# A change to a kernel

A Trainium2 kernel in raw Bass. Each change is traced through the code before it is run; then its result is given, and at the end why.

## The inputs

From the reference program:

~~~python
D_MODEL = 1024
BATCH = 1
SEQ = 1024
DEPTH = 1
DEC_BATCH = 8
DEC_SEQ = 16
PAST_LEN = 512
CHUNK = 64
Q_BLOCK = 128
MIX_DIM = D_MODEL
SSD_WIDTH = MIX_DIM // 2
SSD_HEADDIM = 64
SSD_HEADS = SSD_WIDTH // SSD_HEADDIM
SSD_GROUPS = 2
SSD_HPG = SSD_HEADS // SSD_GROUPS
SSD_STATE = 128
SSD_CONV = 4
SSD_CHUNK = CHUNK
SSD_CONV_DIM = SSD_WIDTH + 2 * SSD_GROUPS * SSD_STATE
DA_WIDTH = MIX_DIM - SSD_WIDTH
DA_DK = 64
DA_DV = 2 * DA_DK
DA_HEADS = DA_WIDTH // DA_DV
REL_BUCKETS = 32
REL_MAX_DIST = 128
D_FF = ((8 * D_MODEL // 3 + 127) // 128) * 128
FFN_CONV = 3
EPS = 1e-6
IN_DIM = SSD_WIDTH + SSD_CONV_DIM + SSD_HEADS + 3 * DA_WIDTH
SPLITS = [SSD_WIDTH,
          SSD_WIDTH + SSD_CONV_DIM,
          SSD_WIDTH + SSD_CONV_DIM + SSD_HEADS,
          SSD_WIDTH + SSD_CONV_DIM + SSD_HEADS + DA_WIDTH,
          SSD_WIDTH + SSD_CONV_DIM + SSD_HEADS + 2 * DA_WIDTH]
kernel_name = 'hybrid_ssd_diffattn_streaming_encoder_step'
~~~

The reference program's inputs, by name, type and shape:

~~~text
x_prompt: float32 [1, 1024, 1024]
x_sample: float32 [8, 16, 1024]
c_prompt: float32 [1, 1024]
c_sample: float32 [8, 1024]
cache_k: float32 [1, 8, 512, 4, 128]
cache_v: float32 [1, 8, 512, 4, 128]
state_ssm: float32 [1, 8, 8, 64, 128]
state_ssm_conv: float32 [1, 8, 3, 1024]
state_ffn_conv: float32 [1, 8, 2, 5632]
w_ada: float32 [1, 1024, 6144]
b_ada: float32 [1, 6144]
norm_mix_w: float32 [1, 1024]
w_in: float32 [1, 1024, 3080]
ssm_conv_w: float32 [1, 4, 1024]
ssm_conv_b: float32 [1, 1024]
ssm_dt_bias: float32 [1, 8]
ssm_a_log: float32 [1, 8]
ssm_d: float32 [1, 8]
ssm_norm_w: float32 [1, 512]
lambda_q1: float32 [1, 64]
lambda_k1: float32 [1, 64]
lambda_q2: float32 [1, 64]
lambda_k2: float32 [1, 64]
attn_subln_w: float32 [1, 128]
rel_bias: float32 [32, 4]
w_out: float32 [1, 1024, 1024]
norm_ffn_w: float32 [1, 1024]
w_up: float32 [1, 1024, 5632]
ffn_conv_w: float32 [1, 3, 5632]
ffn_conv_b: float32 [1, 5632]
w_down: float32 [1, 2816, 1024]
final_norm_w: float32 [1024]
~~~

## The kernel

This version passes the check below. Parts that the changes do not touch are left out, as marked.

~~~python
from contextlib import ExitStack
import numpy as np
import concourse.bass as bass
from concourse import mybir
F32 = mybir.dt.float32
F32R = mybir.dt.float32r
ALU = mybir.AluOpType
ACT = mybir.ActivationFunctionType
AX = mybir.AxisListType
P = 128
D = 1024
KT = D // P
SEQ, NB, TS, PAST = 1024, 8, 16, 512
T = SEQ + NB * TS
NT = T // P
NPT = SEQ // P
HS, HP, HN = 8, 64, 128
NH, DK, DV = 4, 64, 128
# ... lines 19 to 25 left out
TG = 384
NG = T // TG
XB_W = 3 + SEQ + NB * (TS + 3)
def constants():
# ... lines 30 to 57 left out
    at, cols = 0, {}
    for k, v in c.items():
        cols[k] = (at, at + v.shape[1])
        at += v.shape[1]
    return np.concatenate([np.asarray(v, np.float32) for v in c.values()], 1), cols, onehot[0:32].astype(np.float32)
def build(nc, a, o):
# ... lines 64 to 71 left out
    x2_d = dram("x2_scratch", (T, D))
# ... lines 73 to 75 left out
    def at(name, shape, off, dt=F32):
        n = int(np.prod(shape[1:])) * 4
        assert off + n <= top, (name, off + n - top)
        return nc.alloc_sbuf_tensor_at(name, shape, dt, offset=off)
    def keep(name, shape, dt=F32):
        off = cursor[0]
        cursor[0] = off + (int(np.prod(shape[1:])) * 4 + 31) // 32 * 32
        return at(name, shape, off, dt)
    class Region:
        def __init__(self, off, end):
            self.off, self.end = off, end
        def __call__(self, name, shape, dt=F32):
# ... lines 88 to 90 left out
            return at(name, shape, off, dt)
    CONST = keep("CONST", [P, NCONST])
    def C(name, rows=P, c0=0, c1=None):
        lo, hi = ccols[name]
        return CONST[0:rows, lo + c0:(hi if c1 is None else lo + c1)]
# ... lines 96 to 98 left out
    XSQ = [at(f"x_squares_unread{i}", [P, D], cursor[0] - (i + 1) * D * 4) for i in range(2)]
# ... lines 100 to 113 left out
    SSY = keep("y_squares", [P, 2 * NT])
    HB = keep("head_vectors", [P, 4, HS])
    DT = keep("dt", [P, NT, HS])
    DTA = keep("dt_a", [P, NT, HS])
    dtt_off = cursor[0]
    DTT = keep("dt_tmp", [P, 2, NT, HS])
    sm_off = cursor[0]
    SM = keep("decay_logs", [P, 176])
    L1 = at("row_sum_1", [P, NH * NPT], sm_off)
    EL = at("eps_of_rows", [P, NH * NPT + 1], sm_off + 4 * NH * NPT)
    ESM = keep("decays", [P, 176])
    KEEP_END = cursor[0]
    R1 = cursor[0]
    R2 = R1 + 2 * KT * T * 4
    R3 = R2 + KT * T * 4
    R4 = R3 + 4 * T * 4
    r = Region(xr_off, xr_off + 8192)
    CROW = r("cond_rows", [NCOND, D])
    CROWS = r("cond_silu", [NCOND, D])
    r = Region(R4, R4 + 2 * (XB_W + T) * 4)
# ... lines 134 to 140 left out
    r = Region(R1, R2)
    HH = r("h_hi", [P, KT, T], F32R)
    HL = r("h_lo", [P, KT, T], F32R)
    HALF = KT // 2 * T * 4
    WA = [at(f"w_ada{i}", [P, KT, 512], R1 + off) for i, off in enumerate((2 * HALF, 0, HALF, 3 * HALF))]
    XIN = at("x_T", [P, NT, KT, P], R2)
    XBC = at("xbc_T", [P, 8, T], R2)
    ZT = at("z_T", [P, 4, T], R3)
# ... lines 149 to 151 left out
    GR = at("gate_rows", [NCOND, 2, D], xr_off)
    r = Region(R4, top)
    XRAW = r("conv_in", [P, 2, XB_W])
    CACC = r("conv_acc", [P, 2, T])
# ... lines 156 to 158 left out
    DTROW = r("dt_by_heads", [HS, T])
    CT = r("cond_T", [P, KT, 32])
    BVEC = r("bias_by_distance", [NH, 384])
    TAILR = at("ssm_tail_rows", [27, D], xr_off)
# ... lines 163 to 172 left out
    CD = at("ssd_chunk_decay", [P, NPT, HS], dtt_off)
# ... lines 174 to 178 left out
    QT = r("q_T", [P, NH, T])
    KTT = r("k_T", [P, NH, T])
    r = Region(R4, top)
    VTOK = r("v_rows", [P, NT, 512])
    tmpa_off = r.off
    TMPA = r("kv_tmp_a", [P, T])
    BH = at("bias_hi", [P, NH, 256], tmpa_off, F32R)
    BL = at("bias_lo", [P, NH, 256], xr_off + 4096, F32R)
    BIASS = at("bias_sample", [P, 144], tmpa_off + 4096)
    TMPB = at("kv_tmp_b", [P, T], xr_off)
    brev_off = tmpa_off + 4096 + 576
    BREV3 = at("bias_flipped_a", [P, 3, 256], brev_off)
    BREV1 = at("bias_flipped_b", [P, 256], xr_off + 4608)
    BREVS = at("bias_flipped_sample", [P, 144], xr_off + 4608 + 1024)
    r = Region(R1, R2)
# ... lines 194 to 198 left out
    VC = [r("v_cache_a", [P, 4, 512]), at("v_cache_b", [P, 4, 512], R2)]
    OT = r("o_T", [P, NH, T])
    ATB = [r("attn_T_a", [P, D])]
    IDR = r("ident_r", [P, P], F32R)
    BIASP = at("bias_prompt", [P, NH, 256], R1)
    ATB.append(at("attn_T_b", [P, D], xr_off))
    KTS = at("k_cache_T", [P, 2, NH, 512], R1)
# ... lines 206 to 209 left out
    OB = r("o_rows_s", [P, P])
    r = Region(xr_off, xr_off + 8192)
    PX = r("probs_new", [P, NB, P])
    r = Region(xr_off + 4096, xr_off + 8192)
    QBD = r("q_blocks", [P, NH, NB, 32])
# ... lines 215 to 222 stand in the diff
    XA = r("x_new", [P, 3, D])
    GMS = r("gate_sample", [P, D])
    XT_ = r("x_tmp", [P, 2, 512])
    GMP = r("gate_prompt", [P, D])
    XM = [[XR[:, 0, :], XR[:, 1, :], X0C[:, :]]] + [[XA[:, jj, :] for jj in range(3)]] * 2
    FROW = at("ffn_conv_rows", [20, 2 * DFF], R4)
# ... lines 229 to 244 left out
    SQJ = at("squares_unread", [P, D], ff - 4 * TG * 4)
# ... lines 246 to 256 left out
    N2R = [[at(f"h2_raw{i}", [P, KT, P], off)
# ... lines 258 to 268 left out
    FROWS = at("ffn_tail_rows", [18, 2 * DFF], h2b)
    ctx = ExitStack()
    with ctx:
        PS = ctx.enter_context(nc.psum_tensor("PS", [P, 8, 512], F32))
        sems = {}
        def sem(name):
            if name not in sems:
                sems[name] = ctx.enter_context(nc.semaphore(name))
            return sems[name]
        count = {}
        def step(e, ins, name):
            count[name] = count.get(name, 0) + 1
            ins.then_inc(sem(name), 1)
            e.wait_ge(sem(name), count[name])
        def mark(ins, name):
            count[name] = count.get(name, 0) + 1
            ins.then_inc(sem(name), 1)
# ... lines 286 to 292 stand in the diff
            return sem(of), ONCE[of].index(name) + 1
        def again(e, name):
            e.wait_ge(sem(name), count[name])
        PHASES = ["ssd", "proj_qkv", "attn_prompt", "attn_sample", "ffn"]
# ... lines 297 to 318 left out
        IN_ORDER = [(n, g) for g in range(NG) for n in range(2)] + [(n, g) for n in range(2, 24) for g in range(NG)]
        def in_done(n):
            return max(q for q, (m, _) in enumerate(IN_ORDER) if m == n) + 1
        def unit_used(n):
            if n < N_OUT0:
                return sem("proj"), in_done(n)
            if n < N_FFN0:
                return sem("out_used"), n - N_OUT0 + 1
# ... lines 327 to 332 left out
        def cols_unit(w, c0):
            return w[0, :, c0:c0 + P].rearrange("(k p) n -> p k n", p=P)
# ... lines 335 to 338 left out
        for c0 in IN_COLS:
            units.append(cols_unit(a["w_in"], c0))
        N_OUT0 = len(units)
# ... lines 342 to 367 left out
        MOD_ACT = [[(g, k) for g in range(NG) for k in HALVES[0]],
# ... lines 369 to 372 left out
        MOD_LO = [[i for i, (g, _) in enumerate(sum(MOD_DVE, [])) if g == group][-1] + 1 for group in range(NG)]
        MOD_LO[2] += 1
        SUMMED = [MIXED.index(("d", 0, FT - 1)), MIXED.index(("d", 0, 2 * FT - 1))]
        SQUARES_AT = {SUMMED[gg] + 2 + jj: (gg, jj) for gg in range(2) for jj in range(3)}
# ... lines 377 to 382 stand in the diff
        def score_bank(i, m):
            return 2 * m if i >= 4 else 4 + m
        PIECES = [sum(1 + (TILE_ORDER[u % NPT] >= 4) for u in range(t)) for t in range(NH * NPT + 1)]
        @block.sync
        def _(sp):
# ... lines 388 to 412 left out
            def pair_in(i):
                if i >= 2:
                    sp.wait_ge(sem("ada_used"), 4 + i - 1)
                c0 = LATE_SECTIONS[i // 4] * D
                for t in range(2):
                    k = 2 * (i % 4) + t
                    sp.dma_start(UA[2 * (i % 2) + t][:, :], a["w_ada"][0, k * P:(k + 1) * P, c0:c0 + D])\
# ... lines 420 to 434 left out
        def _(pe):
            ident = C("ident")
            def turn(out, src, rows=P):
                return pe.transpose(out, src, C("ident", rows, 0, rows))
            pe.wait_ge(sem("cond_in"), 48)
            pe.wait_ge(*once("cond_silu"))
# ... lines 441 to 459 left out
            def ada_sum(c):
# ... lines 461 to 463 left out
                for k in range(4):
                    mm = pe.matmul(PS[:, 6 + c % 2, k * NCOND:(k + 1) * NCOND], MR[:, c % 2, k * P:(k + 1) * P],
                                   C("cond_sum"), start=True, stop=True)
# ... lines 467 to 476 left out
            for j in range(NT):
                x_turn(j)
                if j == 5:
                    pe.wait_ge(*once("cond_T"))
# ... lines 481 to 483 left out
            pe.wait_ge(sem("xT_dve"), NT)
            pe.wait_ge(sem("xT_act"), NT)
# ... lines 486 to 518 left out
            def late_sum(s):
                pe.wait_ge(sem("ada_row"), 4 + s + 1)
                pe.wait_ge(sem("ada_sum_out"), 4 + s)
                if s < 2:
                    for half in range(2):
                        mm = pe.matmul(PS[0:NCOND, 4 + half, :], C(f"cond_sum{half}"), MRL[:, :], start=True, stop=True)
                else:
                    for k in range(KT):
                        mm = pe.matmul(PS[:, 6, k * NCOND:(k + 1) * NCOND], MRL[:, (k % 4) * P:(k % 4 + 1) * P],
                                       C(f"cond_sum{k // 4}"), start=True, stop=True)
# ... lines 529 to 567 left out
            pe.wait_ge(*once("dt_by_heads"))
# ... lines 569 to 576 left out
            pe.wait_ge(*once("dta"))
# ... lines 578 to 586 left out
            def ssd_in(j):
                cols = slice(j * P, (j + 1) * P)
# ... lines 589 to 592 left out
                else:
                    pe.wait_ge(sem("proj_out"), 36)
                    pe.wait_ge(sem("xbc_silu"), 8)
                    pe.wait_ge(*once("tail_rows"))
                    pe.wait_ge(*once("sums_out"))
# ... lines 598 to 614 left out
            def ssd_out(j):
                cols = slice(j * P, (j + 1) * P)
# ... lines 617 to 642 left out
            pe.wait_ge(*once("state_rows"))
            ssd_in(NPT)
            def h0_turn(pr):
                pe.wait_ge(sem(f"h0_in{pr}"), 16)
                if pr == 0:
                    pe.wait_ge(sem("ssd_m"), NT)
                    pe.wait_ge(sem("z_rows"), NT)
# ... lines 650 to 655 left out
            for pr in range(4):
# ... lines 657 to 666 left out
                if pr == 0:
                    pe.wait_ge(sem("xde"), NT)
                    pe.wait_ge(sem("seg_exp"), NT)
# ... lines 670 to 682 left out
            pe.wait_ge(sem("bc_rows"), NT)
            pe.wait_ge(sem("h_new"), 4)
            def kv_turn(i):
# ... lines 686 to 689 left out
                for j in range(NT):
                    mm = turn(PS[:, 4 + j // 3, (j % 3) * P:(j % 3 + 1) * P], src[:, j * P:(j + 1) * P])
                mm.then_inc(sem("kv_turned"), 1)
            def yn_turn(j):
# ... lines 694 to 696 left out
                for k in range(4):
                    mm = turn(PS[:, 3 + 4 * (j % 2), k * P:(k + 1) * P], ZT[:, k, j * P:(j + 1) * P])
# ... lines 699 to 709 left out
            for h in range(NH):
                pe.matmul(PS[:, 6 + h // 2, (h % 2) * 256:(h % 2 + 1) * 256], C("flip"),
                          BREV3[:, h, :] if h < 3 else BREV1[:, :], start=True, stop=True)
            pe.matmul(PS[:, 5, 0:144], C("flip16"), BREVS[:, :], start=True, stop=True)\
# ... lines 714 to 716 left out
            def scores(s):
                h, i = blocks[s]
                W = (i + 1) * P
# ... lines 720 to 723 left out
                for c0 in range(0, W, 512):
                    c1 = min(W, c0 + 512)
                    for m in range(2):
                        pe.matmul(PS[:, S[m] + c0 // 512, 0:c1 - c0], QT[m * DK:(m + 1) * DK, h, i * P:(i + 1) * P],
                                  KTT[m * DK:(m + 1) * DK, h, c0:c1], start=True, stop=c1 <= lo)
                if s == 0:
                    pe.wait_ge(*once("bias_ready"))
# ... lines 731 to 745 left out
            def attn_values(t):
# ... lines 747 to 750 left out
                for k in range(i + 1):
                    mm = pe.matmul(PS[:, 7, 0:P], VTOK[:, k, h * DV:(h + 1) * DV],
# ... lines 753 to 793 left out
            pe.wait_ge(*once("q_blocks"))
# ... lines 795 to 811 left out
            pe.wait_ge(sem("attn_s"), NB)
            turn(PS[:, 6, 320:448], OB[:, :]).then_inc(sem("attn_s_T"), 1)
            phase_end(pe, "attn_sample")
            def o_sum(i):
# ... lines 816 to 839 stand in the diff
                                pe.wait_ge(sem("mix_out"), 6 * (g - 1) + 2 * jj + half + 1)
                            lhs = slice((3 * g + jj) * P, (3 * g + jj + 1) * P)
                            ws = slice(half * 512, (half + 1) * 512)
                            out = PS[:, 2 * jj + half, :]
                            pe.matmul(out, YH[:, f, lhs], WH[n % 3][:, ws], start=(f == 0), stop=False)
                            pe.matmul(out, YH[:, f, lhs], WL[n % 3][:, ws], start=False, stop=False)
                            mm = pe.matmul(out, YL[:, f, lhs], WH[n % 3][:, ws], start=False, stop=(f == KT - 1))
                            if f == KT - 1 and 2 * jj + half < 5:
# ... lines 848 to 854 stand in the diff
                                      FROW[:, c * P:(c + 1) * P], 20)
                        mm.then_inc(sem("pe_once"), 1)
                    if g == 2 and f in OUT_NORM_AT:
                        turn_tile(OUT_NORM_AT.index(f))
# ... lines 859 to 886 left out
            for s, (kind, grp, i) in enumerate(MIXED):
                n = N_MIXED + s
                weights_ready(pe, n)
                if kind == "u":
                    if i == 0:
                        pe.wait_ge(sem("h_lo"), NT)
# ... lines 893 to 896 left out
                gg, f = divmod(i, FT)
# ... lines 898 to 901 left out
                for jj in range(3):
                    for half in range(2):
                        if f == 0 and gg >= 1:
                            pe.wait_ge(sem("down_out"), 6 * (gg - 1) + 2 * jj + half + 1)
                        lhs = slice(jj * P, (jj + 1) * P)
                        ws = slice(half * 512, (half + 1) * 512)
# ... lines 908 to 928 left out
        def _(ve):
# ... lines 930 to 934 left out
            ve.wait_ge(*once("cond_turned"))
# ... lines 936 to 944 left out
            def setup_cols():
# ... lines 946 to 950 left out
                ve.wait_ge(*once("setup_turned"))
# ... lines 952 to 973 left out
            def modulate(blocks):
                for g, k in blocks:
                    n = 3 if g < 2 else 2
                    cols = slice(g * TG, g * TG + n * P)
                    x = XIN[:, 3 * g:3 * g + n, k, :]
                    hi = HH[:, k, cols].bitcast(F32).rearrange("p (j n) -> p j n", j=n)
                    lo = HL[:, k, cols].rearrange("p (j n) -> p j n", j=n)
                    ve.wait_ge(sem("mod_hi"), MOD_HI[g, k])
                    if g == 2:
                        mark(ve.tensor_tensor(lo, x, hi, ALU.subtract), "mod_lo")
                        continue
                    ch(ve.scalar_tensor_tensor(out=x, in0=x, scalar=AM[:, k, 0:1], in1=hi, op0=ALU.mult, op1=ALU.subtract))
# ... lines 986 to 994 left out
            for j in range(6, NT):
# ... lines 996 to 1087 left out
            ve.wait_ge(*once("dt_raw"))
            out(ve.tensor_copy(DTROW[:, :].rearrange("p (g n) -> p g n", g=NG), PS[0:HS, 4:7, 0:TG]), "dve_once")
            ve.wait_ge(*once("dt_turned"))
# ... lines 1091 to 1095 left out
            ve.wait_ge(*once("dt_ln"))
# ... lines 1097 to 1107 left out
            ve.wait_ge(*once("sums"))
            out(ve.tensor_copy(SM[:, :], PS[:, 7, 0:176]), "dve_once")
            ve.wait_ge(*once("tails_turned"))
            ve.wait_ge(sem("gates_out"), 32)
            out(ve.tensor_copy(TAILR[:, :].rearrange("p (a n) -> p a n", a=2), PS[0:27, 4:6, :]), "dve_once")
            ve.wait_ge(*once("decays"))
# ... lines 1114 to 1134 left out
            def ssd_tile_out(j):
# ... lines 1136 to 1155 left out
                out(ve.tensor_tensor(ZT[:, :, j * P:(j + 1) * P], YX[:, :].rearrange("p (k n) -> p k n", k=4),
                                     ZT[:, :, j * P:(j + 1) * P], ALU.mult), "ssd_y")
# ... lines 1158 to 1164 left out
            ve.wait_ge(*once("state_turned"))
# ... lines 1166 to 1173 left out
            for pr in range(4):
                if pr % 2 == 0:
                    if pr:
                        ve.wait_ge(sem("h_add"), pr)
                    out(ve.tensor_tensor(SEG[:, 1, :, :], BC2[0][:, pr // 2, :].unsqueeze(1).to_broadcast([P, NB, P]),
                                         C("inblk").unsqueeze(2).to_broadcast([P, NB, P]), ALU.mult), "b_blocks")
# ... lines 1180 to 1187 left out
                again(ve, "dve_step")
                out(ve.tensor_tensor(H0[pr], H0[pr], PS[:, 3:5, :].rearrange("p b n -> p (b n)"), ALU.add), "h_new")
            ve.wait_ge(sem("ssd_out"), NT)
            ve.wait_ge(*once("yo_rows"))
# ... lines 1192 to 1194 left out
            def y_rows(j):
                for g in range(2):
                    y = ZT[:, 2 * g:2 * g + 2, j * P:(j + 1) * P]
                    mark(ve.tensor_scalar(y, y, SSY[:, 2 * j + g:2 * j + g + 1], None, ALU.mult),
                         "dve_step" if g == 0 else "yn")
            def y_cols(j):
                ve.wait_ge(sem("yn_turned"), j + 1)
                mark(ve.tensor_tensor(ZT[:, :, j * P:(j + 1) * P], PS[:, 3 + 4 * (j % 2), :].rearrange("p (k n) -> p k n", k=4),
                                      VCOL[:, 16:20].unsqueeze(2).to_broadcast([P, 4, P]), ALU.mult), "y_cols")
            ve.wait_ge(*once("ssy_sd"))
            ch(ve.reciprocal(SSY[:, :], SSY[:, :]))
            y_rows(0)
            for j in range(NT):
                if j + 1 < NT:
# ... lines 1209 to 1225 left out
            ve.wait_ge(*once("bias_turned"))
            mark(ve.tensor_copy(BIASP[:, 0:2, :], PS[:, 6, :].rearrange("p (h n) -> p h n", h=2)), "dve_step")
            mark(ve.tensor_copy(IDR[:, :], C("ident")), "dve_step")
            mark(ve.tensor_copy(BIASS[:, :], PS[:, 5, 0:144]), "dve_step")
            ch(ve.tensor_copy(BIASP[:, 2:4, :], PS[:, 7, :].rearrange("p (h n) -> p h n", h=2)))
            ch(ve.tensor_tensor(BIASP[:, :, P:2 * P], BIASP[:, :, P:2 * P],
                                C("future").unsqueeze(1).to_broadcast([P, NH, P]), ALU.add))
            ch(ve.tensor_copy(BH[:, :, :], BIASP[:, :, :]))
            out(ve.tensor_tensor(BL[:, :, :], BIASP[:, :, :], BH[:, :, :].bitcast(F32), ALU.subtract), "dve_once")
# ... lines 1235 to 1248 left out
            for s in range(NBK + 1):
                if s < NBK:
                    h, i = blocks[s]
                    W = (i + 1) * P
                    for m in range(2):
# ... lines 1254 to 1256 left out
                        c0 = 512 * score_bank(i, m)
                        mark(ve.tensor_reduce(MX[:, 2 * (s % 2) + m:2 * (s % 2) + m + 1], PSF[:, c0:c0 + W], AX.X,
# ... lines 1259 to 1263 left out
            ch(ve.tensor_scalar(EL[:, 0:NH * NPT], EL[:, 0:NH * NPT], -1.0, DV * EPS, ALU.add, ALU.mult))
# ... lines 1265 to 1268 left out
            for m in range(2):
                for h in range(NH):
                    ins = ve.tensor_copy(QBD[m * DK:(m + 1) * DK, h, :, m * TS:(m + 1) * TS],
                                         QT[m * DK:(m + 1) * DK, h, SEQ:T].rearrange("p (b t) -> p b t", b=NB))
                    if (m, h) != (1, NH - 1):
                        mark(ins, "dve_step")
            again(ve, "dve_step")
# ... lines 1276 to 1282 left out
            def weights(b):
# ... lines 1284 to 1289 left out
                out(ve.tensor_scalar(CSEL[:, b % 2, :], C("pick"), RL[:, 0:1], None, ALU.mult), "combine")
# ... lines 1291 to 1294 left out
            for b in range(NB):
# ... lines 1296 to 1302 left out
                if b + 1 < NB:
                    keys_out(b + 1)
                weights(b)
                if b >= 1:
# ... lines 1307 to 1343 stand in the diff
                    x = X[b // 2][:, (b % 2) * 512:(b % 2 + 1) * 512]
                    mark(ve.tensor_tensor(x, x, tmp[:, b % 2, :], ALU.add), added)
                for b in range(6):
                    bank_done(b)
                    if b >= 2:
                        again(ve, added)
                    mark(ve.tensor_tensor(tmp[:, b % 2, :], PS[:, b, :], gates[b // 2][:, (b % 2) * 512:(b % 2 + 1) * 512],
                                          ALU.mult), read)
                    if b >= 1:
                        add(b - 1)
                add(5)
                again(ve, added)
            ve.wait_ge(sem("gm_in"), 32)
            for g in range(3):
                def mix_done(b):
                    if b < 5:
                        ve.wait_ge(sem("out_bank"), 5 * g + b + 1)
                    else:
                        ve.wait_ge(sem("out_used"), (g + 1) * KT)
                    ve.wait_ge(sem(f"rows_in{b // 2}"), 16 * (g + 1))
                if g == 2:
                    first_six_normed()
                gate_and_add(mix_done, [GMS if 3 * g + jj == NPT else GMP for jj in range(3)], XM[g], XT_, "mix_out", "x_new")
                if g == 1:
                    ve.wait_ge(*once("ffn_turned"))
# ... lines 1369 to 1388 left out
            def conv(grp, buf, dst, c, bias):
                LP, n = (NA, NA) if grp == 0 else (256, TG)
                for t in range(3 - grp):
                    w = FFNC[:, c, t:t + 1]
                    for part, src in enumerate(parts(grp, buf, t)):
                        d = dst[:, 0:LP] if part == 0 else dst[:, LP:n].rearrange("p (b t) -> p b t", b=NB)
                        if t == 0 and grp == 0 and bias:
# ... lines 1396 to 1402 left out
                    again(ve, "dve_step")
# ... lines 1404 to 1433 left out
            def late_raw(jj):
                def inc(ins, half):
                    out(ins, "h_raw")
                for half in range(2):
# ... lines 1438 to 1456 left out
                    again(ve, "dve_step")
# ... lines 1458 to 1473 left out
            def w_lo(n):
                if n >= NU or not lo_on_dve(n):
                    return
                ve.wait_ge(sem("w_hi"), n + 1)
                mark(ve.tensor_tensor(WL[n % 3][:, :], WR[:, n % 3, :], WH[n % 3][:, :].bitcast(F32), ALU.subtract),
# ... lines 1479 to 1504 left out
        def _(ac):
# ... lines 1506 to 1510 left out
            def load(dst, src, name):
                dma_count[name] = dma_count.get(name, 0) + 16
                ac.dma_start(dst, src).then_inc(sem(name), 16)
            def of_samples(i):
                return bass.AP(gates_d.tensor, (i * NCOND + 1) * D, [[D, NB], [0, TS], [1, D]])
            def w_hi(n):
                if n >= NU:
                    return
                if n >= 3:
                    ac.wait_ge(*unit_used(n - 3))
                ac.wait_ge(sem(f"w_raw{n % 3}"), 16 * (n // 3 + 1))
                mark(ac.activation(WH[n % 3][:, :], WR[:, n % 3, :], ACT.Copy), "w_hi")
# ... lines 1523 to 1526 left out
            def x_stats(g):
# ... lines 1528 to 1534 left out
                mark(ac.activation(STAT[:, 3 * g:3 * g + 3], STAT[:, 48 + 3 * g:51 + 3 * g], ACT.Sqrt, bias=C("eps"),
                                   scale=1.0 / D), "x_sd")
# ... lines 1537 to 1567 left out
            def modulated_hi(blocks):
                for g, k in blocks:
                    n = 3 if g < 2 else 2
                    cols = slice(g * TG, g * TG + n * P)
# ... lines 1572 to 1607 left out
            for q in range(6):
                in_rows_out(*IN_ORDER[q])
                if q == 4:
                    w_hi(3)
            xbc_silu(0)
            for n in range(2, 12):
                w_hi(n + 2)
                if n == 10:
                    mark(ac.activation(HB[:, 3, :], HB[:, 1, :], ACT.Exp), "act_step")
                    mark(ac.activation(LAM[:, 0:2], LAM[:, 0:2], ACT.Exp), "act_step")
                    ac.wait_ge(*once("dt_n"))
                    ch(ac.activation(DTT[:, 0, :, :], DTT[:, 1, :, :], ACT.Exp))
                    out(ac.activation(DTT[:, 1, :, :], DTT[:, 0, :, :], ACT.Ln, bias=1.0), "act_once")
                if 2 <= n < 8:
                    ac.wait_ge(sem("tails"), n - 1)
                for g in range(NG):
# ... lines 1624 to 1627 left out
            def h0_load(pr):
                load(H0[pr].rearrange("p (b n) -> p b n", b=NB), h0_d[pr * P:(pr + 1) * P, :, :], f"h0_in{pr}")
            ac.wait_ge(*once("sums_out"))
            out(ac.activation(ESM[:, :], SM[:, :], ACT.Exp), "act_once")
            def ssd_squares(j):
                ac.wait_ge(sem("ssd_y"), j + 1)
                for g in range(2):
                    ch(ac.activation(YSQ[:, :, :], ZT[:, 2 * g:2 * g + 2, j * P:(j + 1) * P], ACT.Square,
                                     accum_out=SSY[:, 2 * j + g:2 * j + g + 1]))
            for j in range(NT):
# ... lines 1638 to 1642 left out
                mark(ac.activation(BC2[j % 2][:, :, :], PS[:, 2, :].rearrange("p (g n) -> p g n", g=4), ACT.Copy),
                     "bc_rows")
                ac.wait_ge(sem("seg"), j + 1)
                mark(ac.activation(SEG[:, j % 2, :, :], PS[:, 3:5, :].rearrange("p b (h n) -> p (b h) n", n=P), ACT.Exp),
                     "seg_exp")
                mark(ac.activation(ZT[:, :, j * P:(j + 1) * P], PS[:, 1, :].rearrange("p (k n) -> p k n", k=4), ACT.Copy),
# ... lines 1649 to 1654 left out
            for j in (NT - 2, NT - 1):
                ssd_squares(j)
            phase_end(ac, "ssd")
            out(ac.activation(SSY[:, :], SSY[:, :], ACT.Sqrt, bias=C("eps"), scale=1.0 / 256), "act_once")
            for n in range(12, 24):
                w_hi(n + 2)
# ... lines 1661 to 1665 left out
                for g in range(NG):
# ... lines 1667 to 1669 left out
                    cols = slice(g * TG, (g + 1) * TG)
                    if i < 0:
                        ins = ac.activation(QT[:, n - 12, cols], src, ACT.Copy, scale=DK ** -0.5)
                    elif i < 4:
                        ins = ac.activation(KTT[:, i, cols], src, ACT.Copy)
                    else:
                        ins = ac.activation((TMPA if i % 2 == 0 else TMPB)[:, cols], src, ACT.Copy)
                    mark(ins, "proj_out")
            phase_end(ac, "proj_qkv")
            def kc_load(b):
                load(KC[:, b % 2, :, :], a["cache_k"][0, b].rearrange("(k p) h n -> p k (h n)", p=P), f"kc_in{b % 2}")
            def vc_load(b):
                load(VC[b % 2][:, :, :], a["cache_v"][0, b].rearrange("(k p) h n -> p k (h n)", p=P), f"vc_in{b % 2}")
# ... lines 1683 to 1688 left out
            def exps(s, m):
                i, q = blocks[s][1], s % 2
                W, c0 = (i + 1) * P, 512 * score_bank(i, m)
# ... lines 1692 to 1694 left out
                mark(ac.activation(PR[:, q, m, 0:W], PSF[:, c0:c0 + W], ACT.Exp, bias=MX[:, 2 * q + m:2 * q + m + 1],
                                   accum_out=L1[:, s:s + 1] if m == 0 else LS[:, q:q + 1]), "exp")
            def attn_T_out(t, piece):
                W = (blocks[t][1] + 1) * P
# ... lines 1699 to 1701 left out
                c0, c1 = 512 * piece, min(W, 512 * piece + 512)
                mark(ac.activation(ATB[t % 2][:, c0:c1], PS[:, 6, 0:c1 - c0], ACT.Copy), "attn_T")
            def o_rows_out(t):
                h, i = blocks[t]
                ac.wait_ge(sem("o"), t + 1)
                mark(ac.activation(OT[:, h, i * P:(i + 1) * P], PS[:, 7, 0:P], ACT.Copy), "o_out")
# ... lines 1708 to 1718 left out
            def keys_out(b):
                for h in (0, 2):
# ... lines 1721 to 1723 left out
                    mark(ac.activation(KTS[:, b % 2, h, :], PS[:, 0, :], ACT.Copy), "kc_T_act")
            def o_out(b):
                mark(ac.activation(OT[:, :, SEQ + b * TS:SEQ + (b + 1) * TS],
                                   PS[:, 6, 320:448].rearrange("p (h n) -> p h n", h=NH)[:, :, 0:TS], ACT.Copy), "act_step")
            def attn_out(b):
# ... lines 1729 to 1733 left out
                else:
                    ac.wait_ge(*once("q_blocks"))
                if b >= 1:
                    o_out(b - 1)
                for k in range(5):
                    mark(ac.activation(ATS[:, k, :, 0:TS], PS[:, 6, k * 64:(k + 1) * 64].rearrange("p (h n) -> p h n", h=NH),
                                       ACT.Copy), "act_step" if k < 4 else "attn_s")
            keys_out(0)
            ac.wait_ge(*once("q_blocks"))
            vc_load(1)
            for b in range(NB):
# ... lines 1745 to 1753 left out
                mark(ac.activation(PSS[b % 2][:, :], PSF[:, s0:s0 + PAST + TS], ACT.Exp, bias=MX[:, b % 2:b % 2 + 1],
                                   accum_out=LS[:, b % 2:b % 2 + 1]), "exp_s")
                if b >= 1:
                    attn_out(b - 1)
            attn_out(NB - 1)
# ... lines 1759 to 1800 stand in the diff
                    if (g, f) == (0, 4):
                        load(GMS[:, :], of_samples(0), "gm_in")
                    if (g, f) in ((0, 5), (2, 4)):
                        for jj in range(3):
                            if g == 0:
                                ac.wait_ge(sem(f"rows_in{jj}"), 16)
                            else:
                                ac.wait_ge(sem(f"rows_out{jj}"), 16)
                            load(XA[:, jj, :], x_all[3 * (1 + g // 2) + jj], f"rows_in{jj}")
                    if (g, f) == (2, 0):
# ... lines 1811 to 1813 left out
                        ac.wait_ge(*once("ffn_turned"))
# ... lines 1815 to 1819 left out
            def last_sd(jj, n):
                out(ac.activation(STAT[:, 36 + jj:36 + jj + n], STAT[:, 44 + jj:44 + jj + n], ACT.Sqrt, bias=C("eps"),
                                  scale=1.0 / D), "y_sd")
# ... lines 1823 to 1825 left out
            def late_fetch(jj):
                load(XR[:, jj % 2, :], x2_tile(6 + jj), f"xr_in{jj % 2}")
            def late_stats(jj):
# ... lines 1829 to 1831 left out
                out(ac.activation(STAT[:, jj:jj + 1], STAT[:, 48 + jj:49 + jj], ACT.Sqrt, bias=C("eps"),
                                  scale=1.0 / D), "h_sd")
            def late_split(jj):
                ac.wait_ge(sem("h_raw"), 2 * (6 + jj + 1))
                mark(ac.activation(FH[1][:, :, jj * P:(jj + 1) * P], N2R[1][jj], ACT.Copy), "h_hi")
            def g_hi(grp, i):
# ... lines 1838 to 1840 left out
                gg, f = divmod(i, FT)
                ac.wait_ge(sem("gated"), FT * grp + f + 1)
                mark(ac.activation(GH[i % 2][:, :], GT[:, f, gg * TG:(gg + 1) * TG], ACT.Copy), "g_hi")
            def silu(grp, f):
# ... lines 1845 to 1851 left out
                mark(ac.activation(CGS[grp][:, 0:n], CG[grp][:, 0:n], ACT.Silu, bias=FFNC[:, FT + f, 3:4]), "gate_silu")
            for i, (u, g) in enumerate(UP_ORDER):
                f = u // 2
                last = up_done(0, u) == i + 1
                if g == 0 and (u == 0 or u >= 3):
                    w_hi(N_FFN0 + u + 2)
# ... lines 1858 to 1861 left out
                mark(ac.activation(U[:, 2 + g * TG:2 + (g + 1) * TG], PS[:, i % 8, 0:TG], ACT.Copy), "up_out")
                if u < 2 and last:
                    w_hi(N_FFN0 + u + 3)
# ... lines 1865 to 1875 left out
            for s, (kind, grp, i) in enumerate(MIXED):
                n = N_MIXED + s
                w_hi(n + 2)
                if kind == "u":
# ... lines 1880 to 1885 left out
                    if f >= 1 and i % 2:
                        again(ac, "gate_silu")
# ... lines 1888 to 1893 left out
                    mark(ac.activation(U[:, 2:258], src[:, 0:256], ACT.Copy), "act_step")
                    mark(ac.activation(smp[:, :, 2:2 + TS], src[:, 256:TG].rearrange("p (b t) -> p b t", b=NB),
                                       ACT.Copy), "act_step")
                    if i % 2 == 0:
                        ins = ac.activation(V[:, 0:TG], src, ACT.Identity, scale=tap, bias=FFNC[:, f, 3:4])
                    else:
                        ins = ac.activation(V[:, 0:TG], src, ACT.Copy, scale=tap)
# ... lines 1901 to 1908 left out
                if (kind, grp) == ("d", 0):
# ... lines 1910 to 1916 left out
                    if i == SPLIT_AT[2]:
                        load(FG[:, :], gates_d[1, 0:1, :].to_broadcast([P, D]), "fg_in")
                        load(FNW[:, :], a["final_norm_w"].rearrange("(o d) -> o d", o=1).to_broadcast([P, D]), "fg_in")
                        load(FGS[:, :], of_samples(1), "fg_in")
                        for jj in range(3):
                            load(YA[:, jj, :], x2_tile(jj), f"rows_in{jj}")
                    if i == FT + 12:
                        for jj in range(3):
                            ac.wait_ge(sem(f"rows_out{jj}"), 16 * (2 + 1))
                            load(YA[:, jj, :], x2_tile(3 + jj), f"rows_in{jj}")
# ... lines 1927 to 1932 left out
                if (kind, grp, i) == ("d", 1, 8):
                    for jj in range(3):
                        ac.wait_ge(sem(f"rows_out{jj}"), 16 * (2 + 2))
                        load(YA[:, jj, :], x2_tile(6 + jj), f"rows_in{jj}")
# ... lines 1937 to 1941 left out
        def _(gp):
            def w_lo(n):
# ... lines 1944 to 1947 left out
                gp.wait_ge(sem("w_hi"), n + 1)
                mark(gp.tensor_tensor(WL[n % 3][:, :], WR[:, n % 3, :], WH[n % 3][:, :].bitcast(F32), ALU.subtract), "w_lo")
            def store(dst, src, name):
                gp.dma_start(dst, src).then_inc(sem(name), 16)
            gp.wait_ge(*once("bias_vec"))
# ... lines 1953 to 1955 left out
            def norm_tile(n0, jj, raw, hi, lo):
                gp.wait_ge(sem("h_hi"), n0 + jj + 1)
                c0 = jj * P
# ... lines 1959 to 1970 left out
            gp.wait_ge(*once("dta"))
# ... lines 1972 to 1974 left out
            gp.wait_ge(*once("tail_rows"))
# ... lines 1976 to 1978 left out
            def store_state():
                gp.wait_ge(*once("state_rows"))
# ... lines 1981 to 2035 left out
            for g in range(3):
                for f in range(KT):
                    w_lo(N_OUT0 + g * KT + f + 2)
                    if g == 0 and f in (3, 5):
                        y = f // 2
                        cols = slice(y * TG, (y + 1) * TG)
                        gp.wait_ge(sem("y_hi"), y + 1)
# ... lines 2043 to 2112 left out
~~~

## The check

Each version is built for the chip and then run in the instruction-level simulator with its race detector on. The run must end, and the outputs must be finite and agree with the reference within bounds. A version can fail by a data race, a semaphore race, a deadlock, NaN or inf, wrong values, a read of memory that it has not written, or a refusal by the build. The simulator fills memory that was never written with NaN and refuses most reads of bytes that still belong to an earlier tile.

## Change 1, to the kernel above

~~~diff
--- before.py
+++ after.py
@@ -215,8 +215,9 @@
     YH = at("y_hi", [P, KT, T], R2, F32R)
     YL = at("y_lo", [P, KT, T], R1, F32R)
     r = Region(R4, top)
-    SQ = r("o_squares", [P, 4, 512])
-    RST = r("o_rstd", [P, NT, 512])
+    SQ = r("o_squares", [P, 4, TG])
+    RST = r("o_rstd", [P, NG * NH, TG])
+    ORAW = at("o_normed", [P, 4, TG], R1 + KT * T * 4 + 4096)
     r = Region(R1 + KT * T * 4, R2)
     X0C = r("x_new_first", [P, D])
     r.off += 8192
@@ -286,7 +287,7 @@
         ONCE = {
             "pe_once": ["cond_turned", "setup_turned", "dt_raw", "dt_turned", "tails_turned", "sums", "state_turned", "yo_rows", "bias_turned", "ffn_turned"],
             "dve_once": ["cond_T", "bias_vec", "dt_by_heads", "dt_n", "dta", "sums_out", "tail_rows", "state_rows", "bias_ready", "q_blocks"],
-            "act_once": ["cond_silu", "dt_ln", "decays", "ssy_sd", "o_rstd"],
+            "act_once": ["cond_silu", "dt_ln", "decays", "ssy_sd"],
         }
         def once(name):
             of = next(k for k, v in ONCE.items() if name in v)
@@ -377,6 +378,8 @@
         Y_SD_AT = {SUMMED[gg] + 4: gg for gg in range(2)}
         Y_FINAL_AT = {SUMMED[gg] + 5 + jj: (gg, jj) for gg in range(2) for jj in range(3)}
         TURN_AT, SPLIT_AT, TAIL_AT = [0, 1, 4], [1, 2, 5], 7
+        NC = NG * NH
+        O_SUMS_BEFORE = {0: range(0, 4), 1: range(4, 6), 3: range(6, 8), 4: range(8, 10), 5: range(10, 12)}
         LATE_FETCH, LATE_STATS = 2 * FT - 8, [2 * FT - 5, 2 * FT - 4]
         LATE_SECTIONS = [2, 5, 3, 4]
         TILE_ORDER = [7, 0, 6, 1, 5, 2, 4, 3]
@@ -816,24 +819,25 @@
                 if i >= 2:
                     pe.wait_ge(sem("o_ln"), i - 1)
                 pe.wait_ge(sem("o_sq"), i + 1)
-                pe.matmul(PS[:, 6 + i % 2, :], C("ones"), SQ[:, i % 4, :], start=True, stop=False)
-                for q in range(4):
-                    h, j = divmod(4 * i + q, NT)
+                pe.matmul(PS[:, 6 + i % 2, 0:TG], C("ones"), SQ[:, i % 4, :], start=True, stop=False)
+                g, h = divmod(i, NH)
+                for q in range(3):
+                    j = 3 * g + q
                     row = h * NPT + TILE_ORDER.index(j) if j < NPT else NH * NPT
                     mm = pe.matmul(PS[:, 6 + i % 2, q * P:(q + 1) * P], EL[:, row:row + 1].to_broadcast([P, P]), ident,
-                                   start=False, stop=q == 3)
+                                   start=False, stop=q == 2)
                 mm.then_inc(sem("o_sum"), 1)
             for g in range(3):
                 for f in range(KT):
                     n = N_OUT0 + g * KT + f
-                    if g == 0 and f < 3:
-                        for i in range(3 * f, 3 * f + 3):
+                    if g == 0:
+                        for i in O_SUMS_BEFORE.get(f, ()):
                             o_sum(i)
                     weights_ready(pe, n)
                     if f < 4:
                         pe.wait_ge(*((sem("yz_lo"), 1) if g == 0 else (sem("yz_lo_late"), g)))
                     else:
-                        pe.wait_ge(sem("yo_lo"), ((f - 4) * T + (g + 1) * TG - 1) // 512 + 1)
+                        pe.wait_ge(sem("yo_lo"), NH * g + f - 4 + 1)
                     for jj in range(3):
                         for half in range(2):
                             if f == 0 and g >= 1:
@@ -848,7 +852,7 @@
                                 mm.then_inc(sem("out_bank"), 1)
                     mm.then_inc(sem("out_used"), 1)
                     if (g, f) == (1, KT - 1):
-                        pe.wait_ge(sem("o_ln"), NT)
+                        pe.wait_ge(sem("o_ln"), NC)
                         pe.wait_ge(sem("ffn_rows"), 48)
                         for c in range(2 * FT):
                             mm = turn(PS[:, 6 + c // FT, (c % FT) * 20:(c % FT + 1) * 20],
@@ -1307,37 +1311,45 @@
                     o_rows(b - 1)
             o_rows(NB - 1)
             phase_end(ve, "attn_sample")
-            OTF = OT[:, :, :].rearrange("p h t -> p (h t)")
-            for i in range(NT):
-                if i == 3:
-                    ve.wait_ge(sem("y_hi"), 1)
-                    mark(ve.tensor_tensor(YL[:, 0:4, 0:TG], ZT[:, :, 0:TG], YH[:, 0:4, 0:TG].bitcast(F32), ALU.subtract),
-                         "yz_lo")
+            def o_cols(i):
+                g, h = divmod(i, NH)
+                return h, slice(g * TG, (g + 1) * TG)
+            def o_square(i):
+                h, cols = o_cols(i)
                 if i >= 4:
                     ve.wait_ge(sem("o_sum"), i - 3)
-                o_c = OTF[:, i * 512:(i + 1) * 512]
-                mark(ve.tensor_tensor(SQ[:, i % 4, :], o_c, o_c, ALU.mult), "o_sq")
-            YLF = YL[:, :, :].rearrange("p k t -> p (k t)")
-            YHF = YH[:, :, :].rearrange("p k t -> p (k t)")
+                mark(ve.tensor_tensor(SQ[:, i % 4, :], OT[:, h, cols], OT[:, h, cols], ALU.mult), "o_sq")
             def o_normed(i):
-                if i < 4:
-                    ve.wait_ge(sem("o_sum"), NT)
-                else:
+                h, cols = o_cols(i)
+                if i >= 4:
                     ve.wait_ge(sem("yo_lo"), i - 3)
-                mark(ve.scalar_tensor_tensor(out=SQ[:, i % 4, :], in0=OTF[:, i * 512:(i + 1) * 512],
+                mark(ve.scalar_tensor_tensor(out=ORAW[:, i % 4, :], in0=OT[:, h, cols],
                                              scalar=VCOL[:, 20:21], in1=RST[:, i, :],
                                              op0=ALU.mult, op1=ALU.mult), "yo_raw")
             def o_low(i):
+                h, cols = o_cols(i)
                 ve.wait_ge(sem("yo_hi"), i + 1)
-                c0 = 4 * T + i * 512
-                mark(ve.tensor_tensor(YLF[:, c0:c0 + 512], SQ[:, i % 4, :], YHF[:, c0:c0 + 512].bitcast(F32),
+                mark(ve.tensor_tensor(YL[:, 4 + h, cols], ORAW[:, i % 4, :], YH[:, 4 + h, cols].bitcast(F32),
                                       ALU.subtract), "yo_lo")
-            ve.wait_ge(*once("o_rstd"))
-            for i in range(NT + 2):
-                if i < NT:
-                    o_normed(i)
-                if i >= 2:
-                    o_low(i - 2)
+            def o_group(i0, i1):
+                for i in range(i0, i1 + 2):
+                    if i < i1:
+                        o_normed(i)
+                    if i >= i0 + 2:
+                        o_low(i - 2)
+            o_square(0)
+            o_square(1)
+            ve.wait_ge(sem("y_hi"), 1)
+            mark(ve.tensor_tensor(YL[:, 0:4, 0:TG], ZT[:, :, 0:TG], YH[:, 0:4, 0:TG].bitcast(F32), ALU.subtract),
+                 "yz_lo")
+            for i in range(2, 6):
+                o_square(i)
+            ve.wait_ge(sem("o_rstd"), 1)
+            o_group(0, NH)
+            for i in range(6, NC):
+                o_square(i)
+            ve.wait_ge(sem("o_rstd"), 2)
+            o_group(NH, NC)
             def gate_and_add(bank_done, gates, X, tmp, read, added):
                 def add(b):
                     ve.wait_ge(sem(read), count[read] - (1 if b < 5 else 0))
@@ -1759,42 +1771,56 @@
             ac.wait_ge(sem("attn_s_T"), NB + 1)
             o_out(NB - 1)
             phase_end(ac, "attn_sample")
-            YHF = YH[:, :, :].rearrange("p k t -> p (k t)")
             def y_hi(g):
                 cols = slice(g * TG, (g + 1) * TG)
                 mark(ac.activation(YH[:, 0:4, cols], ZT[:, :, cols], ACT.Copy), "y_hi")
             def o_ln(i):
                 ac.wait_ge(sem("o_sum"), i + 1)
-                mark(ac.activation(RST[:, i, :], PS[:, 6 + i % 2, :], ACT.Ln, bias=C("eps"), scale=1.0 / DV), "o_ln")
+                mark(ac.activation(RST[:, i, :], PS[:, 6 + i % 2, 0:TG], ACT.Ln, bias=C("eps"), scale=1.0 / DV), "o_ln")
+            def o_rstd(i0, i1):
+                again(ac, "o_ln")
+                mark(ac.activation(RST[:, i0:i1, :], RST[:, i0:i1, :], ACT.Exp, scale=-0.5), "o_rstd")
             def o_hi(i):
+                g, h = divmod(i, NH)
                 ac.wait_ge(sem("yo_raw"), i + 1)
-                c0 = 4 * T + i * 512
-                mark(ac.activation(YHF[:, c0:c0 + 512], SQ[:, i % 4, :], ACT.Copy), "yo_hi")
+                mark(ac.activation(YH[:, 4 + h, g * TG:(g + 1) * TG], ORAW[:, i % 4, :], ACT.Copy), "yo_hi")
             for jj in range(3):
                 load(XM[0][jj], x_all[jj], f"rows_in{jj}")
             load(GMP[:, :], gates_d[0, 0:1, :].to_broadcast([P, D]), "gm_in")
             y_hi(0)
             w_hi(N_OUT0 + 2)
-            for f in range(3):
-                for i in range(3 * f, 3 * f + 3):
-                    o_ln(i)
-                if f >= 1:
-                    w_hi(N_OUT0 + f + 2)
-                if f < 2:
-                    y_hi(f + 1)
-            again(ac, "o_ln")
-            mark(ac.activation(RST[:, :, :], RST[:, :, :], ACT.Exp, scale=-0.5), "act_once")
-            for i in range(NT):
+            for i in range(NH):
+                o_ln(i)
+            o_rstd(0, NH)
+            for i in range(NH):
                 o_hi(i)
-                if i in (1, 5):
-                    w_hi(N_OUT0 + 5 + i // 4)
+            w_hi(N_OUT0 + 3)
+            o_ln(4)
+            o_ln(5)
+            y_hi(1)
+            w_hi(N_OUT0 + 4)
+            w_hi(N_OUT0 + 5)
+            o_ln(6)
+            o_ln(7)
+            y_hi(2)
+            w_hi(N_OUT0 + 6)
+            o_ln(8)
+            o_ln(9)
+            w_hi(N_OUT0 + 7)
+            o_ln(10)
+            o_ln(11)
+            o_rstd(NH, NC)
+            for i in range(NH, NC):
+                o_hi(i)
+                if i % 2:
+                    w_hi(N_OUT0 + 8 + (i - NH) // 2)
             x2_tile = lambda j: x2_d[j * P:(j + 1) * P, :]
             for g in range(3):
                 for f in range(KT):
-                    if g or f >= 5:
+                    if (g, f) >= (1, 2):
                         w_hi(N_OUT0 + g * KT + f + 2)
                     if (g, f) == (0, 4):
-                        ac.wait_ge(sem("yo_lo"), NT)
+                        ac.wait_ge(sem("yo_lo"), NC)
                         load(FROW[0:3, :], a["ffn_conv_w"][0], "ffn_rows")
                         load(FROW[3:4, :], a["ffn_conv_b"], "ffn_rows")
                         load(FROW[4:20, :], a["state_ffn_conv"][0].rearrange("b t c -> (b t) c"), "ffn_rows")
~~~

### Trace

1. The hunks in order.
 - Allocation: SQ becomes [P,4,384] and RST [P,12,384], both at R4. ORAW [P,4,384] is new at R1+KT*T*4+4096.
 - ONCE: "o_rstd" leaves act_once and becomes its own semaphore.
 - Constants: NC = 12, and O_SUMS_BEFORE places 12 sums before f = 0, 1, 3, 4, 5.
 - PE: o_sum goes to 384 columns in banks 6/7 with three EL matmuls. The yo_lo wait becomes NH*g+f-4+1, and the o_ln wait becomes NC.
 - DVE: squares, o_normed and o_low are split by (g,h), with o_group(0,4) and o_group(4,12).
 - ACT: o_ln, o_rstd and o_hi are reordered, w_hi calls up to N_OUT0+11 are moved ahead of the g,f loop, the loop's w_hi starts at (1,2), and the yo_lo wait becomes NC.

2. Sizes. T = 1152, NT = 9, NG = 3, TG = 384. SQ was 4*512*4 = 8192 bytes and is now 6144. RST was 9*512*4 = 18432 and is now 12*384*4 = 18432. R4 shrinks.

3. Does ORAW meet a neighbour? R2-R1 = 73728. YL ends at 36864 and X0C is 36864..40960. The skip is 40960..49152, XA 49152..61440, GMS to 65536, XT_ to 69632, GMP to 73728. ORAW is 40960..47104, inside the skip. OT comes from the earlier Region(R1, R2), after lines 194 to 198, which are left out. Whether OT starts below 47104 is not visible, so this stays undecided.

4. Sum indices. Chunk i = 4g+h. i=0 gives j 0..2, h 0; i=6 gives g=1, h=2, j 3..5; i=11 gives g=2, h=3, j 6..8, where j=8 uses row NH*NPT = 32. EL has 33 columns. Each group starts with start=True over 384 columns and ends on q==2. 384 fp32 fit in one 2 KiB bank. The indices hold.

5. Bank and slot reuse. o_sum(i) waits o_ln ≥ i-1, so chunk i-2 has been read out of its bank. o_square(i) waits o_sum ≥ i-3, so chunk i-4 was consumed. o_normed(i) waits yo_lo ≥ i-3, so ORAW slot i%4 is free of both o_hi(i-4) and o_low(i-4), since low waited on yo_hi. RST[0:4] is read after o_rstd 1 and RST[4:12] after o_rstd 2, and `again(ac, "o_ln")` precedes each Exp. o_ln(4) and later write rows outside 0:4.

6. PE reading YL and YH. For f=4, g=0 the wait is yo_lo ≥ 1, which is chunk (0,0). For f=7, g=2 it is 12, which is chunk (2,3). Each matches the column block read.

7. Does the start of the ACT order progress? y_hi(0) lets DVE do yz_lo and squares 2..5. PE sums 0..3 run in turn with ACT's o_ln 0..3 (sum 2 waits o_ln 1, sum 3 waits o_ln 2), then ACT does o_rstd → 1 and o_hi 0..3, with DVE o_group(0,4) answering. w_hi(N_OUT0+3) waits `unit_used(n - 3)`, which is out_used ≥ 1: PE f=0, whose weights are already split. o_ln(4) and o_ln(5) use sums issued before f=1. w_hi +4 and +5 need out_used 2 and 3, which are f=1 and f=2. GpSimd at f=3 wants y_hi ≥ 2, and y_hi(1) is already issued. No block here.

8. Middle. Sums 6,7 stand before f=3, then w_hi(+6) needs out_used 4. Sums 8,9 stand before f=4, then w_hi(+7) needs 5, and f=4 needs yo_lo ≥ 1, reached in o_group(0,4). Sums 10,11 stand before f=5, and o_sq 12 needs o_sum 8. o_rstd → 2. All reachable.

9. Last stretch of ACT: `for i in range(NH, NC)`, odd i, `w_hi(N_OUT0 + 8 + (i - NH) // 2)`.
 - i=5: 1//2 = 0, unit +8, needs out_used ≥ 6.
 - i=7: unit +9, needs 7.
 - i=9: unit +10, needs 8, the last of g=0.
 - i=11: 7//2 = 3, unit +11, so unit_used(N_OUT0+8) gives `sem("out_used"), n - N_OUT0 + 1` = 9.
 The ninth increment of out_used belongs to (g,f) = (1,0).

10. Can PE finish (1,0) at that moment? Its matmuls stand behind `if f == 0 and g >= 1`, a wait for mix_out ≥ 6*0+2*jj+half+1, so first mix_out ≥ 1. mix_out is the `read` name of gate_and_add, on DVE. DVE completes o_group(4,12), because o_hi(11) was issued before this w_hi, and then meets `ve.wait_ge(sem("gm_in"), 32)`.

11. Who raises gm_in? GMP's load before the chunks gives 16. The other 16 is `load(GMS[:, :], of_samples(0), "gm_in")` under `(g, f) == (0, 4)` in the ACT loop. That loop comes after the `for i in range(NH, NC)` block on the same queue. ACT is held in w_hi(N_OUT0+11) and never reaches it.

12. Is there an escape? The waits form a ring: ACT holds for out_used 9, PE for mix_out 1, DVE for gm_in 32, and gm_in 32 needs ACT past its hold. In the earlier code only units up to +6 preceded the loop, and unit +11 came at (1,1), after the GMS load at (0,4), so 32 was reached. ACT's whole stretch from attn_sample to that loop is printed, and it has no other gm_in load. The load helper adds 16 each time, so two loads are needed for 32.

13. Operand legality: ORAW is SBUF fp32, read by ACT and DVE. The YH and YL writes keep their F32R tiles. The Exp on RST[:, i0:i1, :] is an ordinary pattern. Nothing here should make the build refuse.

14. Weighing. The slot and semaphore arithmetic of the new chunks closes. ORAW's distance from OT is undecided because the lines are left out. The ring in steps 9 to 12 does not depend on timing: every schedule brings ACT to the early split of unit +11 before it issues the GMS load. The run is expected to stop with ACT, PE and DVE waiting on each other.

Verdict before the run: it deadlocks (chance of passing: 3 in 100).

### Result

The version deadlocked.

~~~text
DeadlockException: Deadlock detected!
simulate(): machine quiescent with 41 timeline(s) still parked — deadlock:
  core 0 I-11741: parked on SemWait { wait: SyncWait { sync_type: semaphore, id: 224, ant_name: Some("gm_in"), wait_mode: sem_ge_imm, wait_value: Some(32), wait_reg: None }, receive_overhead_ns: 11 }
  core 0 I-14799: parked on SemWait { wait: SyncWait { sync_type: semaphore, id: 184, ant_name: Some("out_used"), wait_mode: sem_ge_imm, wait_value: Some(9), wait_reg: None }, receive_overhead_ns: 4 }
  core 0 I-16422: parked on SemWait { wait: SyncWait { sync_type: semaphore, id: 232, ant_name: Some("w_hi"), wait_mode: sem_ge_imm, wait_value: Some(36), wait_reg: None }, receive_overhead_ns: 35 }
  core 0 I-352: parked on SemWait { wait: SyncWait { sync_type: semaphore, id: 111, ant_name: Some("w_lo"), wait_mode: sem_ge_imm, wait_value: Some(36), wait_reg: None }, receive_overhead_ns: 0 }
  core 0 I-4974: parked on SemWait { wait: SyncWait { sync_type: semaphore, id: 188, ant_name: Some("mix_out"), wait_mode: sem_ge_imm, wait_value: Some(1), wait_reg: None }, receive_overhead_ns: 29 }
[cut]
~~~

## Trying a fix

Steps 9 to 12 found it: the cut message parks waits on `gm_in` 32, `out_used` 9 and `mix_out` 1, and `w_hi` 36 is unit N_OUT0+11's split, as N_OUT0 is 24. Repair: issue that split after the GMS load, at (1, 1); only it crosses into g=1.

~~~diff
--- before.py
+++ after.py
@@ -1813,10 +1813,10 @@
             for i in range(NH, NC):
                 o_hi(i)
-                if i % 2:
+                if i % 2 and i < NC - 1:
                     w_hi(N_OUT0 + 8 + (i - NH) // 2)
             x2_tile = lambda j: x2_d[j * P:(j + 1) * P, :]
             for g in range(3):
                 for f in range(KT):
-                    if (g, f) >= (1, 2):
+                    if (g, f) >= (1, 1):
                         w_hi(N_OUT0 + g * KT + f + 2)
                     if (g, f) == (0, 4):
~~~

The early loop now splits units +8 to +10, needing at most `out_used` 8, which is all of g=0 and has no `mix_out` wait. The loop then loads GMS at (0, 4) and splits +11 at (1, 1), +12 at (1, 2), so each unit is split once and in order. The remaining risk is ORAW's place against OT, which rests on lines left out, and whatever the stop hid in later code; a pass is likely. Chance of passing: 84 in 100.

The patched version passed the check.

The run confirms that splitting unit N_OUT0+11 at (1, 1) cures the ring, and that ORAW raised no fault in the simulator; the patched version was not run on a chip. It gives up the early split of that one unit and adds no wait. Awaiting GMS only at g=2, the first group that uses it, would be another place to mend, untested here.

## Why change 1 failed

The deciding rule is that a wait must not stand on an in-order stream ahead of the instruction that its own release needs. That change 1 breaks it follows from the code's semaphore counts and the order of ACT's instructions. The starting kernel kept it: it split only up to N_OUT0+6 before the loop and reached +11 at (1,1), after the GMS load. A chip would hang too: the Trainium skill's page on debugging hangs lists unsatisfiable semaphore waits as a cause.

The trace in hindsight. The verdict was right, and steps 9 to 12 decided it. Step 3 left open whether ORAW meets OT, because OT's start rests on left-out lines; the patched version keeps ORAW where it is and passes, which settles it for the simulator only.

To carry over. When an instruction with a wait is moved earlier on an in-order stream, compute the count that the wait demands, follow through the other engines what must run before that count is reached, and check that none of it stands later on that same stream.
